# A change to a kernel

A Trainium2 kernel in Tile for eight cores. Each change is traced through the code before it is run; then its result is given, and at the end why.

## The inputs

From the reference program:

~~~python
D_MODEL = 1024
BATCH = 1
SEQ = 512
DEPTH = 1
MEM_LEN = 256
MOBA_HEADS = 8
MOBA_HEAD_DIM = 64
MOBA_BLOCK = 256
MOBA_TOPK = 3
FOX_HEADS = 8
FOX_HEAD_DIM = 64
MEM_HEADS = 4
MEM_HEAD_DIM = 128
Q_BLOCK = 128
ROPE_THETA = 500000.0
ROPE_FRACTION_DIV = 4
N_BRANCHES = 3
D_FF = ((-((-8 * D_MODEL) // 3)) + 255) // 256 * 256
NORM_EPS = 1e-6
MOBA_WIDTH = MOBA_HEADS * MOBA_HEAD_DIM
FOX_WIDTH = FOX_HEADS * FOX_HEAD_DIM
MEM_WIDTH = MEM_HEADS * MEM_HEAD_DIM
IN_SIZES = (MOBA_WIDTH,) * 3 + (FOX_WIDTH,) * 3 + (FOX_HEADS, MEM_WIDTH) + (D_MODEL,) * N_BRANCHES
D_IN = sum(IN_SIZES)
kernel_name = "hybrid_moba_fox_memory_layer"
_drawn_inputs = setup_float32
def setup_float32(seed: int = 0) -> dict:
    key = jax.random.key(0)
    ks = jax.random.split(key, 24)
    L = DEPTH
    def normal(k, shape, scale):
        return jax.random.normal(k, shape, jnp.float32) * scale
    def gain(k, shape):
        return 1.0 + 0.1 * jax.random.normal(k, shape, jnp.float32)
    return {
        "x": normal(ks[0], (BATCH, SEQ, D_MODEL), 1.0),
        "mem": normal(ks[1], (BATCH, MEM_LEN, D_MODEL), 1.0),
        "g_mix": gain(ks[2], (L, D_MODEL)),
        "w_in": normal(ks[3], (L, D_MODEL, D_IN), D_MODEL ** -0.5),
        "b_forget": 4.0 + 0.5 * jax.random.normal(ks[4], (L, FOX_HEADS), jnp.float32),
        "g_q_moba": gain(ks[5], (L, MOBA_HEAD_DIM)),
        "g_k_moba": gain(ks[6], (L, MOBA_HEAD_DIM)),
        "g_q_fox": gain(ks[7], (L, FOX_HEAD_DIM)),
        "g_k_fox": gain(ks[8], (L, FOX_HEAD_DIM)),
        "g_q_mem": gain(ks[9], (L, MEM_HEAD_DIM)),
        "g_k_mem": gain(ks[10], (L, MEM_HEAD_DIM)),
        "g_mem": gain(ks[11], (L, D_MODEL)),
        "w_mem_kv": normal(ks[12], (L, D_MODEL, 2 * MEM_WIDTH), D_MODEL ** -0.5),
        "w_br_moba": normal(ks[13], (L, MOBA_WIDTH, D_MODEL), MOBA_WIDTH ** -0.5),
        "w_br_fox": normal(ks[14], (L, FOX_WIDTH, D_MODEL), FOX_WIDTH ** -0.5),
        "w_br_mem": normal(ks[15], (L, MEM_WIDTH, D_MODEL), MEM_WIDTH ** -0.5),
        "w_out": normal(ks[16], (L, D_MODEL, D_MODEL), D_MODEL ** -0.5),
        "g_ffn": gain(ks[17], (L, D_MODEL)),
        "w_gate": normal(ks[18], (L, D_MODEL, D_FF), D_MODEL ** -0.5),
        "w_up": normal(ks[19], (L, D_MODEL, D_FF), D_MODEL ** -0.5),
        "w_down": normal(ks[20], (L, D_FF, D_MODEL), D_FF ** -0.5),
    }
def setup_float32(seed=0):
    import zlib
    import numpy as np
    out = dict(_drawn_inputs(seed))
    spreads = {}
    factors = {'g_q_moba': 5.983,
     'g_k_moba': 5.891,
     'g_q_fox': 4.584,
     'g_k_fox': 4.977,
     'g_q_mem': 8.0,
     'g_k_mem': 8.0,
     'g_mem': 6.234}
    for name, (base, spread) in spreads.items():
        noise = np.random.default_rng([zlib.crc32(name.encode()), seed]).standard_normal(out[name].shape)
        drawn = base * np.exp(spread * noise) if base else spread * noise
        out[name] = jnp.asarray(drawn.astype(out[name].dtype))
    for name, factor in factors.items():
        out[name] = (out[name] * factor).astype(out[name].dtype)
    return out
def setup_inputs():
    return {k: jnp.asarray(v).astype(jnp.bfloat16) for k, v in setup_float32(0).items()}
~~~

## The kernel

This version passes the check below. Lines that stand in the diff are not repeated here, as marked.

~~~python
from contextlib import ExitStack
import ml_dtypes
import numpy as np
from concourse import mybir, bass
bf = mybir.dt.bfloat16
f32 = mybir.dt.float32
AF = mybir.ActivationFunctionType
OP = mybir.AluOpType
AX = mybir.AxisListType
G = [list(range(8))]
ALL = ("core_a", "core_b", "hbm")
EPS = 1e-6
def input_shard_spec():
    return {
        "w_br_moba": (None, None, ALL),
        "w_br_fox": (None, None, ALL),
        "w_br_mem": (None, None, ALL),
        "w_out": (None, None, ALL),
        "w_gate": (None, None, ALL),
        "w_up": (None, None, ALL),
# ... lines 21 to 26 stand in the diff
    out = outs[0]
    pid = nc.sync.partition_id()
    pidv = nc.vector.partition_id()
    S.preload_act_table_set("natural_log_exp_and_others")
    def after(a, *bs):
        for b in bs:
            tc.add_manual_dep(a.ins, b.ins.name, mybir.DependencyInfo(mybir.DependencyClass.NoSync, mybir.DependencyReason.DATA),
                              reason="engine order")
    ii = np.arange(128)
    cb = np.zeros((128, 5, 128), np.float32)
    cb[:, 0] = np.eye(128)
    cb[:, 1] = (ii[:, None] <= ii[None, :]) * -1.0
    cb[:, 2] = -1.0
    cb[:, 3] = (ii[None, :] > ii[:, None]) * -1e30
    cb[:, 4] = 2 * np.eye(128)
    inv = 1.0 / (500000.0 ** (np.arange(8) * 2.0 / 16))
    ang = (np.arange(512)[:, None] * inv[None, :])
    cf = np.zeros((128, 2, 4, 16), np.float32)
    for t in range(4):
        a = ang[t * 128:(t + 1) * 128]
        cf[:, 0, t] = np.concatenate([np.cos(a), np.cos(a)], 1)
        cf[:, 1, t] = np.concatenate([np.sin(a), -np.sin(a)], 1)
    cbd = nc.inline_tensor(cb.reshape(128, 640).astype(ml_dtypes.bfloat16))
    cfd = nc.inline_tensor(cf.reshape(128, 128))
    es = ExitStack()
    sb = es.enter_context(tc.sbuf_pool(name="sb", bufs=1))
    wk = es.enter_context(tc.sbuf_pool(name="wk", bufs=2))
    pbig = es.enter_context(tc.psum_pool(name="pbig", bufs=2))
    ptp = es.enter_context(tc.psum_pool(name="ptp", bufs=3))
    py = es.enter_context(tc.psum_pool(name="py", bufs=1))
    yall = [sb.tile([128, 8, 256], bf, name=f"yall{c}") for c in range(2)]
    ycall = sb.tile([128, 8, 256], bf, name="ycall")
    mall = [sb.tile([128, 8, 256], bf, name=f"ma{c}") for c in range(2)]
    x2all = [sb.tile([128, 8, 256], bf, name=f"xa{c}") for c in range(2)]
    drs = [sb.tile([128, 8, 128], bf, name=f"dr{rt}") for rt in range(4)]
    fas = [sb.tile([128, 8, 128], bf, name=f"fa{rt}") for rt in range(4)]
    every = [*yall, ycall, *mall, *x2all, *drs, *fas]
    cc = es.enter_context(tc.collective(replica_groups=G, shared_outs=[e[:] for e in every], sems=len(every)))
    left = list(cc.sems)
    def bcast(dst, src, pat, kind="repeat"):
        r = left.pop(0)
        inc = cc.remote_dma_broadcast_einops(dst, src, remote_sem=r, **{kind: pat})
        cc.wait_inc(r, inc, acquire=[dst])
    cbt = sb.tile([128, 5, 128], bf, name="cbt")
    S.dma_start(out=cbt[:].rearrange("p a b -> p (a b)"), in_=cbd[:, :])
# ... lines 72 to 92 stand in the diff
    S.dma_start(out=grope[:, 0, :], in_=ins["g_q_moba"][0:1, 0:16].to_broadcast([128, 16]))
    S.dma_start(out=grope[:, 1, :], in_=ins["g_k_moba"][0:1, 0:16].to_broadcast([128, 16]))
    grB = sb.tile([10, 128], bf, name="grB")
    P.dma_start(out=grB[0:1, 64:128], in_=ins["g_q_moba"][0:1, :])
    P.dma_start(out=grB[0:1, 0:64], in_=ins["g_q_fox"][0:1, :])
    P.dma_start(out=grB[1:2, 64:128], in_=ins["g_k_moba"][0:1, :])
    P.dma_start(out=grB[1:2, 0:64], in_=ins["g_k_fox"][0:1, :])
    P.dma_start(out=grB[2:10, :], in_=ins["g_ffn"][0].rearrange("(k p) -> k p", p=128))
    gmemb = sb.tile([128, 2, 128], bf, name="gmemb")
    P.dma_start(out=gmemb[:, 0, :], in_=ins["g_q_mem"][0:1, :].to_broadcast([128, 128]))
# ... lines 103 to 118 stand in the diff
                          in_=w[0, :, bass.ds(pid * 128 + 3592 + 1024 * b, 128)].rearrange("(k p) c -> p k c", p=128))
    wbr = sb.tile([128, 8, 128], bf, name="wbr")
    nc.sync.dma_start(out=wbr[64:128], in_=ins["w_br_moba"][0].rearrange("(r d) c -> d r c", d=64))
    nc.sync.dma_start(out=wbr[0:64], in_=ins["w_br_fox"][0].rearrange("(r d) c -> d r c", d=64))
    wbc = sb.tile([128, 4, 128], bf, name="wbc")
    nc.sync.dma_start(out=wbc[:], in_=ins["w_br_mem"][0].rearrange("(r d) c -> d r c", d=128))
    xo = sb.tile([128, 4, 128], bf, name="xo")
    nc.sync.dma_start(out=xo[:], in_=x[0, :, bass.ds(pid * 128, 128)].rearrange("(t p) c -> p t c", p=128))
    wo = sb.tile([128, 8, 128], bf, name="wo")
    nc.sync.dma_start(out=wo[:], in_=ins["w_out"][0].rearrange("(r d) c -> d r c", d=128))
    wgu = sb.tile([128, 2, 8, 352], bf, name="wgu")
    nc.sync.dma_start(out=wgu[:, 0], in_=ins["w_gate"][0].rearrange("(k p) c -> p k c", p=128))
    nc.sync.dma_start(out=wgu[:, 1], in_=ins["w_up"][0].rearrange("(k p) c -> p k c", p=128))
# ... lines 132 to 141 stand in the diff
    V.memset(sel[32:33, :], 1.0)
    cka = sb.tile([33, 512], bf, name="cka")
    V.memset(cka[:], 0.0)
    halfp = sb.tile([128, 1], f32, name="halfp")
    V.memset(halfp[:], -0.5)
    epst = sb.tile([128, 1], f32, name="epst")
# ... lines 148 to 169 stand in the diff
        for tab, k in ((ropeC, 0), (ropeS, 1)):
            P.tensor_tensor(tab[:, :, i, :], cft[:, k, :, :], grope[:, i, :].unsqueeze(1).to_broadcast([128, 4, 16]), OP.mult)
# ... lines 172 to 177 stand in the diff
    def stats(i, src):
        sq = wk.tile([128, 1024], bf, name="sqj")
        S.activation(sq[:], src, AF.Square, accum_out=stat[:, i, 0:1])
    def rstat(i, n):
# ... lines 182 to 402 stand in the diff
    rb = sb.tile([128, 4], bf, name="rb")
    V.tensor_copy(rb[:], stat[:, 0:4, 1])
    rbp = ptp.tile([128, 512], f32, name="rbp", tag="tp")
    for t in range(4):
# ... lines 407 to 414 stand in the diff
        for k in range(8):
# ... lines 416 to 425 stand in the diff
        zc = py.tile([128, 256], f32, name="zc", tag="y")
        for r in range(8):
            for h in range(2):
                T.matmul(z[:, h, 0:256], lhsT=wbr[h * 64:h * 64 + 64, r, :], rhs=yall[c][h * 64:h * 64 + 64, r, :],
                         start=(r == 0), stop=(r == 7))
        for r in range(4):
            T.matmul(zc[:], lhsT=wbc[:, r, :], rhs=ycall[:, 2 * r + c, :], start=(r == 0), stop=(r == 3))
        m = [wk.tile([128, 256], bf, name=f"m{b}") for b in range(3)]
        for b, zz in ((0, z[:, 1, 0:256]), (1, z[:, 0, 0:256]), (2, zc[:])):
            V.scalar_tensor_tensor(m[b][:], th[:, b, c * 256:c * 256 + 256], 1.0, zz, OP.add, OP.mult)
        V.tensor_tensor(m[0][:], m[0][:], m[1][:], OP.add)
# ... lines 437 to 442 stand in the diff
            T.matmul(xp[:, t * 128:t * 128 + 128], lhsT=xo[:, 2 * c + t, :], rhs=id2, start=(t == 0), stop=False)
        for r in range(8):
            T.matmul(xp[:], lhsT=wo[:, r, :], rhs=mall[c][:, r, :], start=False, stop=(r == 7))
# ... lines 446 to 493 stand in the diff
~~~

## The check

Each version is built for the chip and then run in the instruction-level simulator with its race detector on. The run must end, and the outputs must be finite and agree with the reference within bounds. A version can fail by a data race, a semaphore race, a deadlock, NaN or inf, wrong values, a read of memory that it has not written, or a refusal by the build. The simulator fills memory that was never written with NaN and refuses most reads of bytes that still belong to an earlier tile. Tile gives a tile its slot at its first write; tiles of one tag take their slots in the order in which the code first writes them, while other ready work may be reordered; a deadlock over slots is found when the kernel is built.

## Change 1, to the kernel above

~~~diff
--- before.py
+++ after.py
@@ -21,6 +21,9 @@
         "w_down": (None, ALL, None),
     }
 def kernel(tc, ins, outs):
+    with tc.manual_schedule():
+        _body(tc, ins, outs)
+def _body(tc, ins, outs):
     nc = tc.nc
     V, S, P, T = nc.vector, nc.scalar, nc.gpsimd, nc.tensor
     x, mem, w = ins["x"], ins["mem"], ins["w_in"]
@@ -72,21 +75,36 @@
     idb, tri, triones, msk, id2 = cbt[:, 0, :], cbt[:, 1, :], cbt[:, 1:3, :], cbt[:, 3, :], cbt[:, 4, :]
     m1 = cbt[:, 2, :]
     xs = [sb.tile([128, 1024], bf, name=f"xs{t}") for t in range(4)]
-    for t in (0, 1):
+    ms = [sb.tile([128, 1024], bf, name=f"ms{t}") for t in range(2)]
+    wq = sb.tile([128, 8, 386], bf, name="wq")
+    wmk = sb.tile([128, 8, 128], bf, name="wmk")
+    wmv = sb.tile([128, 8, 128], bf, name="wmv")
+    wc = sb.tile([128, 8, 128], bf, name="wc")
+    h2 = pid // 2
+    def cols(src, o, n):
+        return src[0, :, bass.ds(o, n)].rearrange("(k p) c -> p k c", p=128)
+    def load_x(t):
         nc.sync.dma_start(out=xs[t][:], in_=x[0, 128 * t:128 * t + 128, :])
+    def load_m(t):
+        nc.sync.dma_start(out=ms[t][:], in_=mem[0, 128 * t:128 * t + 128, :])
+    load_x(0)
+    nc.sync.dma_start(out=wmk[:], in_=cols(ins["w_mem_kv"], h2 * 128, 128))
+    for b in range(2):
+        for j in range(3):
+            nc.sync.dma_start(out=wq[:, :, (1 - b) * 192 + j * 64:(1 - b) * 192 + j * 64 + 64],
+                              in_=cols(w, pid * 64 + (b * 3 + j) * 512, 64))
+        if b == 0:
+            nc.sync.dma_start(out=wq[:, :, 384:385], in_=cols(w, pid + 3072, 1))
+    load_x(1)
+    nc.sync.dma_start(out=wc[:], in_=cols(w, h2 * 128 + 3080, 128))
+    load_x(2)
+    load_m(0)
+    load_x(3)
+    load_m(1)
+    nc.sync.dma_start(out=wmv[:], in_=cols(ins["w_mem_kv"], h2 * 128 + 512, 128))
     grA = sb.tile([16, 128], bf, name="grA")
     S.dma_start(out=grA[0:8, :], in_=ins["g_mix"][0].rearrange("(k p) -> k p", p=128))
     S.dma_start(out=grA[8:16, :], in_=ins["g_mem"][0].rearrange("(k p) -> k p", p=128))
-    wq = sb.tile([128, 8, 386], bf, name="wq")
-    for b in range(2):
-        for j in range(3):
-            nc.sync.dma_start(
-                out=wq[:, :, (1 - b) * 192 + j * 64:(1 - b) * 192 + j * 64 + 64],
-                in_=w[0, :, bass.ds(pid * 64 + (b * 3 + j) * 512, 64)].rearrange("(k p) c -> p k c", p=128))
-        if b == 0:
-            nc.sync.dma_start(out=wq[:, :, 384:385], in_=w[0, :, bass.ds(pid + 3072, 1)].rearrange("(k p) c -> p k c", p=128))
-    for t in (2, 3):
-        nc.sync.dma_start(out=xs[t][:], in_=x[0, 128 * t:128 * t + 128, :])
     cft = sb.tile([128, 2, 4, 16], f32, name="cft")
     S.dma_start(out=cft[:].rearrange("p a b c -> p (a b c)"), in_=cfd[:, :])
     grope = sb.tile([128, 2, 16], bf, name="grope")
@@ -103,16 +121,6 @@
     P.dma_start(out=gmemb[:, 1, :], in_=ins["g_k_mem"][0:1, :].to_broadcast([128, 128]))
     bfo = sb.tile([128, 1], bf, name="bfo")
     nc.sync.dma_start(out=bfo[:], in_=ins["b_forget"][0:1, bass.ds(pid, 1)].to_broadcast([128, 1]))
-    h2 = pid // 2
-    wmk = sb.tile([128, 8, 128], bf, name="wmk")
-    wmv = sb.tile([128, 8, 128], bf, name="wmv")
-    wc = sb.tile([128, 8, 128], bf, name="wc")
-    ms = [sb.tile([128, 1024], bf, name=f"ms{t}") for t in range(2)]
-    nc.sync.dma_start(out=wmk[:], in_=ins["w_mem_kv"][0, :, bass.ds(h2 * 128, 128)].rearrange("(k p) c -> p k c", p=128))
-    nc.sync.dma_start(out=wc[:], in_=w[0, :, bass.ds(h2 * 128 + 3080, 128)].rearrange("(k p) c -> p k c", p=128))
-    for t in range(2):
-        nc.sync.dma_start(out=ms[t][:], in_=mem[0, 128 * t:128 * t + 128, :])
-    nc.sync.dma_start(out=wmv[:], in_=ins["w_mem_kv"][0, :, bass.ds(h2 * 128 + 512, 128)].rearrange("(k p) c -> p k c", p=128))
     wg = sb.tile([128, 8, 384], bf, name="wg")
     for b in range(3):
         nc.sync.dma_start(out=wg[:, :, b * 128:b * 128 + 128],
@@ -132,10 +140,10 @@
     wdn = sb.tile([128, 3, 1024], bf, name="wdn")
     nc.sync.dma_start(out=wdn[:, 0:2, :], in_=ins["w_down"][0, 0:256, :].rearrange("(k p) c -> p k c", p=128))
     nc.sync.dma_start(out=wdn[0:96, 2, :], in_=ins["w_down"][0, 256:352, :])
+    wz = sb.tile([128, 512], bf, name="wz")
+    V.memset(wz[:], 0.0)
     ones = sb.tile([128, 1], bf, name="ones")
     V.memset(ones[:], 1.0)
-    wz = sb.tile([128, 512], bf, name="wz")
-    V.memset(wz[:], 0.0)
     sel = sb.tile([33, 128], bf, name="sel")
     V.memset(sel[:], 0.0)
     V.memset(sel[0:1, :], 1.0)
@@ -148,22 +156,15 @@
     V.memset(epst[:], EPS)
     one1 = sb.tile([128, 1], f32, name="one1")
     V.memset(one1[:], 1.0)
-    dummy = pbig.tile([128, 2, 512], f32, name="big")
-    for i in range(16):
-        T.matmul(dummy[:, i % 2, :], lhsT=wz[:, 0:128], rhs=wz[:], start=True, stop=True)
+    def warm(n):
+        d = py.tile([128, 512], f32, name="dummy", tag="y")
+        for _ in range(n):
+            T.matmul(d[:], lhsT=wz[:, 0:128], rhs=wz[:], start=True, stop=True)
+    warm(9)
     gT = sb.tile([128, 26], f32, name="gT")
     gps = py.tile([128, 16], bf, name="gps", tag="y")
     T.transpose(gps[:], grA[:], idb[0:16, 0:16])
     V.tensor_copy(gT[:, 0:16], gps[:])
-    gps2 = py.tile([128, 10], bf, name="gps2", tag="y")
-    T.transpose(gps2[:], grB[:], idb[0:10, 0:10])
-    V.tensor_copy(gT[:, 16:26], gps2[:])
-    gqc = sb.tile([128, 1], f32, name="gqc")
-    V.tensor_scalar(gqc[:], gT[:, 16:17], 0.125, None, OP.mult)
-    V.memset(gqc[64:80, :], 0.125)
-    gkc = sb.tile([128, 1], f32, name="gkc")
-    V.tensor_copy(gkc[:], gT[:, 17:18])
-    V.memset(gkc[64:80, :], 1.0)
     ropeC = sb.tile([128, 4, 2, 16], f32, name="ropeC")
     ropeS = sb.tile([128, 4, 2, 16], f32, name="ropeS")
     for i in range(2):
@@ -172,6 +173,8 @@
     gqk = sb.tile([128, 128], f32, name="gqk")
     P.tensor_tensor(gqk[:], gmemb[:, 0, :], gmemb[:, 1, :], OP.mult)
     P.tensor_scalar(gqk[:], gqk[:], 128 ** -0.5, None, OP.mult)
+    gqc = sb.tile([128, 1], f32, name="gqc")
+    gkc = sb.tile([128, 1], f32, name="gkc")
     stat = sb.tile([128, 8, 3], f32, name="stat")
     xT = sb.tile([128, 4, 8, 128], bf, name="xT")
     mT = sb.tile([128, 2, 8, 128], bf, name="mT")
@@ -182,221 +185,314 @@
         V.tensor_scalar(stat[:, i:i + n, 2], stat[:, i:i + n, 0], EPS / 1024, EPS * EPS, OP.mult, OP.add)
         S.activation(stat[:, i:i + n, 1], stat[:, i:i + n, 0], AF.Ln, bias=epst[:], scale=1.0 / 1024)
         S.activation(stat[:, i:i + n, 1], stat[:, i:i + n, 1], AF.Exp, scale=-0.5)
-    def transp(dst, src):
+    def transp(dst, src, on_act):
         tp = ptp.tile([128, 8, 128], bf, name="tp")
         for k in range(8):
             T.transpose(tp[:, k, :], src[:, k * 128:k * 128 + 128], idb)
-        S.copy(dst[:, 0:4, :], tp[:, 0:4, :])
-        V.tensor_copy(dst[:, 4:8, :], tp[:, 4:8, :])
-    for t in (0, 1):
-        transp(xT[:, t], xs[t])
-        stats(t, xs[t][:])
-    rstat(0, 2)
-    gTb = sb.tile([128, 8], bf, name="gTb")
-    V.tensor_copy(gTb[:], gps[:, 0:8])
-    for o, n in ((192, 64), (256, 64), (320, 64), (384, 1), (0, 64), (64, 64), (128, 64)):
-        V.tensor_tensor(wq[:, :, o:o + n], wq[:, :, o:o + n], gTb[:].unsqueeze(2).to_broadcast([128, 8, n]), OP.mult)
+        if on_act:
+            S.copy(dst, tp[:])
+        else:
+            V.tensor_copy(dst, tp[:])
     qT = [sb.tile([128, 2, 128], bf, name=f"qT{t}") for t in range(2)]
     kT = sb.tile([128, 4, 128], bf, name="kT")
     vv = [sb.tile([128, 2, 64], bf, name=f"vv{t}") for t in range(4)]
     lfh = sb.tile([128, 4], bf, name="lfh")
     lfl = sb.tile([128, 4], bf, name="lfl")
-    def proj(p):
-        pj = pbig.tile([128, 2, 512], f32, name="big")
-        for i in range(2):
+    ymf = [sb.tile([128, 256], bf, name=f"ymf{c}") for c in range(2)]
+    def heads(pj, i):
+        return pj[:, i, 0:384].rearrange("p (b c) -> p b c", b=2)
+    class Pair:
+        def __init__(self, p):
+            self.p = p
+            self.pj = pbig.tile([128, 2, 512], f32, name="big")
+        def proj(self, i):
             for k in range(8):
-                T.matmul(pj[:, i, 0:385], lhsT=xT[:, 2 * p + i, k, :], rhs=wq[:, k, 0:385], start=(k == 0), stop=(k == 7))
-        sq = wk.tile([128, 8, 64], f32, name="sqq")
-        ss = wk.tile([128, 2, 4], f32, name="ss")
-        qk = wk.tile([128, 2, 2, 2, 64], bf, name="qk")
-        S.activation(sq[:].rearrange("p (t b s) d -> p t b (s d)", t=2, b=2),
-                     pj[:, :, 0:384].rearrange("p t (b c) -> p t b c", b=2)[:, :, :, 0:128], AF.Square)
-        V.tensor_reduce(ss[:].rearrange("p t a -> p (t a)"), sq[:], axis=AX.X, op=OP.add)
-        V.scalar_tensor_tensor(ss[:], ss[:], 1.0 / 64, stat[:, 2 * p:2 * p + 2, 2].unsqueeze(2).to_broadcast([128, 2, 4]),
-                               OP.mult, OP.add)
-        sc = wk.tile([128, 2, 4], f32, name="sc")
-        S.activation(sc[:], ss[:], AF.Ln)
-        S.activation(sc[:], sc[:], AF.Exp, scale=-0.5)
-        for i in range(2):
-            V.tensor_tensor(qk[:, i].rearrange("p s b d -> p b s d"),
-                            pj[:, i, 0:384].rearrange("p (b c) -> p b c", b=2)[:, :, 0:128].rearrange("p b (s d) -> p b s d", s=2),
-                            sc[:, i].rearrange("p (b s) -> p b s", b=2).unsqueeze(3).to_broadcast([128, 2, 2, 64]), OP.mult)
-        ra = wk.tile([128, 2, 2, 2, 16], f32, name="ra")
-        xr = qk[:, :, :, 1, 0:16]
-        V.tensor_tensor(ra[:, 0], xr, ropeC[:, 2 * p:2 * p + 2], OP.mult)
-        V.tensor_tensor(ra[:, 1], xr, ropeS[:, 2 * p:2 * p + 2], OP.mult)
-        V.tensor_tensor(qk[:, :, :, 1, 0:8], ra[:, 0, :, :, 0:8], ra[:, 1, :, :, 8:16], OP.add)
-        V.tensor_tensor(qk[:, :, :, 1, 8:16], ra[:, 0, :, :, 8:16], ra[:, 1, :, :, 0:8], OP.add)
-        tq = ptp.tile([128, 2, 2, 128], bf, name="tq", tag="tp")
-        for s in range(2):
+                T.matmul(self.pj[:, i, 0:385], lhsT=xT[:, 2 * self.p + i, k, :], rhs=wq[:, k, 0:385],
+                         start=(k == 0), stop=(k == 7))
+        def norm(self):
+            p, pj = self.p, self.pj
+            ps = slice(2 * p, 2 * p + 2)
+            sq = wk.tile([128, 8, 64], f32, name="sqq")
+            ss = wk.tile([128, 2, 4], f32, name="ss")
+            S.activation(sq[:].rearrange("p (t b s) d -> p t b (s d)", t=2, b=2),
+                         pj[:, :, 0:384].rearrange("p t (b c) -> p t b c", b=2)[:, :, :, 0:128], AF.Square)
+            V.tensor_reduce(ss[:].rearrange("p t a -> p (t a)"), sq[:], axis=AX.X, op=OP.add)
+            V.scalar_tensor_tensor(ss[:], ss[:], 1.0 / 64, stat[:, ps, 2].unsqueeze(2).to_broadcast([128, 2, 4]), OP.mult, OP.add)
+            self.sc = wk.tile([128, 2, 4], f32, name="sc")
+            S.activation(self.sc[:], ss[:], AF.Ln)
+            S.activation(self.sc[:], self.sc[:], AF.Exp, scale=-0.5)
+            self.z = wk.tile([128, 2], f32, name="z")
+            self.fa = wk.tile([128, 2], f32, name="fa")
+            V.tensor_tensor(self.z[:], pj[:, :, 384], stat[:, ps, 1], OP.mult)
+            V.tensor_tensor(self.z[:], self.z[:], bfo[:].to_broadcast([128, 2]), OP.add)
+            V.scalar_tensor_tensor(self.fa[:], self.z[:], -1.0, self.z[:], OP.mult, OP.min)
+        def scale(self):
+            p, pj, sc = self.p, self.pj, self.sc
+            self.qk = qk = wk.tile([128, 2, 2, 2, 64], bf, name="qk")
             for i in range(2):
-                T.transpose(tq[:, s, i, :], qk[:, i, s].rearrange("p b d -> p (b d)"), idb)
-        S.activation(qT[p][:], tq[:, 0], AF.Copy, scale=gqc[:])
-        V.tensor_scalar(kT[:, 2 * p:2 * p + 2, :], tq[:, 1], gkc[:], None, OP.mult)
-        z = wk.tile([128, 2], f32, name="z")
-        fa = wk.tile([128, 2], f32, name="fa")
-        V.tensor_tensor(z[:], pj[:, :, 384], stat[:, 2 * p:2 * p + 2, 1], OP.mult)
-        V.tensor_tensor(z[:], z[:], bfo[:].to_broadcast([128, 2]), OP.add)
-        V.scalar_tensor_tensor(fa[:], z[:], -1.0, z[:], OP.mult, OP.min)
-        S.activation(fa[:], fa[:], AF.Exp)
-        S.activation(fa[:], fa[:], AF.Ln, bias=one1[:])
-        V.scalar_tensor_tensor(fa[:], z[:], 0.0, fa[:], OP.min, OP.subtract)
-        V.tensor_copy(lfh[:, 2 * p:2 * p + 2], fa[:])
-        V.tensor_tensor(lfl[:, 2 * p:2 * p + 2], fa[:], lfh[:, 2 * p:2 * p + 2], OP.subtract)
-        for i in range(2):
-            S.activation(vv[2 * p + i][:], pj[:, i, 0:384].rearrange("p (b c) -> p b c", b=2)[:, :, 128:192], AF.Copy,
-                         scale=stat[:, 2 * p + i, 1:2])
-        ck = py.tile([33, 2, 128], f32, name="ck", tag="y")
-        steps = [(t_, m1, 2) for t_ in range(2 * p)] + [(2 * p, None, 2), (2 * p + 1, tri, 1)]
-        n = 0
-        for t_, rhs, wd in steps:
-            for l in (lfh, lfl):
-                lhs = l[:, t_:t_ + 1].to_broadcast([128, 33])
-                if rhs is None:
-                    T.matmul(ck[:], lhsT=lhs, rhs=triones, start=(n == 0), stop=False)
-                elif wd == 2:
-                    T.matmul(ck[:], lhsT=lhs, rhs=rhs.unsqueeze(1).to_broadcast([128, 2, 128]), start=(n == 0), stop=False)
+                V.tensor_tensor(qk[:, i].rearrange("p s b d -> p b s d"),
+                                heads(pj, i)[:, :, 0:128].rearrange("p b (s d) -> p b s d", s=2),
+                                sc[:, i].rearrange("p (b s) -> p b s", b=2).unsqueeze(3).to_broadcast([128, 2, 2, 64]), OP.mult)
+            ra = wk.tile([128, 2, 2, 2, 16], f32, name="ra")
+            xr = qk[:, :, :, 1, 0:16]
+            V.tensor_tensor(ra[:, 0], xr, ropeC[:, 2 * p:2 * p + 2], OP.mult)
+            V.tensor_tensor(ra[:, 1], xr, ropeS[:, 2 * p:2 * p + 2], OP.mult)
+            V.tensor_tensor(qk[:, :, :, 1, 0:8], ra[:, 0, :, :, 0:8], ra[:, 1, :, :, 8:16], OP.add)
+            V.tensor_tensor(qk[:, :, :, 1, 8:16], ra[:, 0, :, :, 8:16], ra[:, 1, :, :, 0:8], OP.add)
+            S.activation(self.fa[:], self.fa[:], AF.Exp)
+            S.activation(self.fa[:], self.fa[:], AF.Ln, bias=one1[:])
+            for i in range(2):
+                S.activation(vv[2 * p + i][:], heads(pj, i)[:, :, 128:192], AF.Copy, scale=stat[:, 2 * p + i, 1:2])
+        def turn(self):
+            p, qk, fa, z = self.p, self.qk, self.fa, self.z
+            tk = ptp.tile([128, 2, 128], bf, name="tk", tag="tp")
+            tq = ptp.tile([128, 2, 128], bf, name="tq", tag="tp")
+            for s, d in ((1, tk), (0, tq)):
+                for i in range(2):
+                    T.transpose(d[:, i, :], qk[:, i, s].rearrange("p b d -> p (b d)"), idb)
+            V.scalar_tensor_tensor(fa[:], z[:], 0.0, fa[:], OP.min, OP.subtract)
+            V.tensor_copy(lfh[:, 2 * p:2 * p + 2], fa[:])
+            V.tensor_tensor(lfl[:, 2 * p:2 * p + 2], fa[:], lfh[:, 2 * p:2 * p + 2], OP.subtract)
+            V.tensor_scalar(kT[:, 2 * p:2 * p + 2, :], tk[:], gkc[:], None, OP.mult)
+            S.activation(qT[p][:], tq[:], AF.Copy, scale=gqc[:])
+        def cums(self):
+            p = self.p
+            ck = py.tile([33, 2, 128], f32, name="ck", tag="y")
+            n = 0
+            for t_ in range(2 * p + 2):
+                for l in (lfh, lfl):
+                    lhs = l[:, t_:t_ + 1].to_broadcast([128, 33])
+                    if t_ < 2 * p:
+                        T.matmul(ck[:], lhsT=lhs, rhs=m1.unsqueeze(1).to_broadcast([128, 2, 128]), start=(n == 0), stop=False)
+                    elif t_ == 2 * p:
+                        T.matmul(ck[:], lhsT=lhs, rhs=triones, start=(n == 0), stop=False)
+                    else:
+                        T.matmul(ck[:, 1, :], lhsT=lhs, rhs=tri, start=False, stop=(l is lfl))
+                    n += 1
+            c0 = slice(256 * p, 256 * p + 256)
+            ckf = ck[:].rearrange("p a b -> p (a b)")
+            tb = wk.tile([33, 256], bf, name="tb")
+            S.copy(tb[32:33], ckf[32:33])
+            S.copy(cka[0:1, c0], ckf[0:1])
+            V.tensor_tensor(cka[32:33, c0], ckf[32:33], tb[32:33], OP.subtract)
+    class Attn:
+        def __init__(self, t):
+            self.t, self.n = t, 128 * (t + 1)
+        def scores(self):
+            t, n = self.t, self.n
+            self.s = s = pbig.tile([128, 2, 512], f32, name="big")
+            for h in range(2):
+                T.matmul(s[:, h, 0:n], lhsT=qT[t // 2][h * 64:h * 64 + 64, t % 2, :],
+                         rhs=kT[h * 64:h * 64 + 64, 0:t + 1, :].rearrange("p a b -> p (a b)"), start=True, stop=False)
+            for h in range(2):
+                T.matmul(s[:, h, n - 128:n], lhsT=idb, rhs=msk, start=False, stop=(h == 1))
+            T.matmul(s[:, 0, 0:n], lhsT=sel[:], rhs=cka[:, 0:n], start=False, stop=True)
+        def soft(self):
+            n, s = self.n, self.s
+            nm = wk.tile([128, 2], f32, name="nm")
+            V.tensor_reduce(nm[:], s[:, :, 0:n], axis=AX.X, op=OP.max, negate=True)
+            rs = wk.tile([128, 2], f32, name="rs")
+            self.pr = wk.tile([128, 2, 512], bf, name="pr")
+            for h in range(2):
+                S.activation(self.pr[:, h, 0:n], s[:, h, 0:n], AF.Exp, bias=nm[:, h:h + 1], accum_out=rs[:, h:h + 1])
+            self.rs = rs
+        def diag(self):
+            ri = wk.tile([128, 2], f32, name="ri")
+            V.reciprocal(ri[:], self.rs[:])
+            self.dg = wk.tile([128, 2, 128], bf, name="dg")
+            for h in range(2):
+                V.tensor_scalar(self.dg[:, h, :], idb, ri[:, h:h + 1], None, OP.mult)
+        def turn(self):
+            t = self.t
+            self.pts = [wk.tile([128, 4, 128], bf, name=f"pts{h}") for h in range(2)]
+            for h in range(2):
+                pt = ptp.tile([128, 4, 128], f32, name="pt", tag="tp")
+                for j in range(t + 1):
+                    T.matmul(pt[:, j, :], lhsT=self.pr[:, h, j * 128:j * 128 + 128], rhs=self.dg[:, h, :], start=True, stop=True)
+                if h == 0:
+                    S.copy(self.pts[h][:, 0:t + 1, :], pt[:, 0:t + 1, :])
                 else:
-                    T.matmul(ck[:, 1, :], lhsT=lhs, rhs=rhs, start=False, stop=(l is lfl))
-                n += 1
-        c0 = slice(256 * p, 256 * p + 256)
-        ckf = ck[:].rearrange("p a b -> p (a b)")
-        tb = wk.tile([33, 256], bf, name="tb")
-        S.copy(cka[0:1, c0], ckf[0:1])
-        S.copy(tb[32:33], ckf[32:33])
-        V.tensor_tensor(cka[32:33, c0], ckf[32:33], tb[32:33], OP.subtract)
-    proj(0)
-    for t in (2, 3):
-        transp(xT[:, t], xs[t])
-        stats(t, xs[t][:])
-    rstat(2, 2)
-    proj(1)
-    ymf = [sb.tile([128, 256], bf, name=f"ymf{c}") for c in range(2)]
-    last_exp = []
-    def attn(t):
-        n = 128 * (t + 1)
-        s = pbig.tile([128, 2, 512], f32, name="big")
-        for h in range(2):
-            T.matmul(s[:, h, 0:n], lhsT=qT[t // 2][h * 64:h * 64 + 64, t % 2, :],
-                     rhs=kT[h * 64:h * 64 + 64, 0:t + 1, :].rearrange("p a b -> p (a b)"), start=True, stop=False)
-        T.matmul(s[:, 0, 0:n], lhsT=sel[:], rhs=cka[:, 0:n], start=False, stop=False)
-        for h in range(2):
-            T.matmul(s[:, h, n - 128:n], lhsT=idb, rhs=msk, start=False, stop=True)
-        nm = wk.tile([128, 2], f32, name="nm")
-        V.tensor_reduce(nm[:], s[:, :, 0:n], axis=AX.X, op=OP.max, negate=True)
-        rs = wk.tile([128, 2], f32, name="rs")
-        pr = wk.tile([128, 2, 512], bf, name="pr")
-        for h in range(2):
-            last_exp.append(S.activation(pr[:, h, 0:n], s[:, h, 0:n], AF.Exp, bias=nm[:, h:h + 1], accum_out=rs[:, h:h + 1]))
-        ri = wk.tile([128, 2], f32, name="ri")
-        V.reciprocal(ri[:], rs[:])
-        dg = wk.tile([128, 2, 128], bf, name="dg")
-        for h in range(2):
-            V.tensor_scalar(dg[:, h, :], idb, ri[:, h:h + 1], None, OP.mult)
-        y = py.tile([128, 128], f32, name="y")
-        for h in range(2):
-            pt = ptp.tile([128, 4, 128], f32, name="pt", tag="tp")
-            for j in range(t + 1):
-                T.matmul(pt[:, j, :], lhsT=pr[:, h, j * 128:j * 128 + 128], rhs=dg[:, h, :], start=True, stop=True)
-            pts = wk.tile([128, 4, 128], bf, name=f"pts{h}")
-            if h == 0:
-                S.copy(pts[:, 0:t + 1, :], pt[:, 0:t + 1, :])
-            else:
-                V.tensor_copy(pts[:, 0:t + 1, :], pt[:, 0:t + 1, :])
-            for j in range(t + 1):
-                T.matmul(y[h * 64:h * 64 + 64, :], lhsT=vv[j][:, h, :], rhs=pts[:, j, :], start=(j == 0), stop=(j == t))
-        V.tensor_copy(ymf[t // 2][:, (t % 2) * 128:(t % 2) * 128 + 128], y[:])
+                    V.tensor_copy(self.pts[h][:, 0:t + 1, :], pt[:, 0:t + 1, :])
+        def pv(self):
+            t = self.t
+            y = py.tile([128, 128], f32, name="y")
+            for h in range(2):
+                for j in range(t + 1):
+                    T.matmul(y[h * 64:h * 64 + 64, :], lhsT=vv[j][:, h, :], rhs=self.pts[h][:, j, :], start=(j == 0), stop=(j == t))
+            V.tensor_copy(ymf[t // 2][:, (t % 2) * 128:(t % 2) * 128 + 128], y[:])
     wkl = sb.tile([128, 8, 128], bf, name="wkl")
     wcl = sb.tile([128, 8, 128], bf, name="wcl")
     wkh = sb.tile([128, 8, 128], bf, name="wkh")
     wch = sb.tile([128, 8, 128], bf, name="wch")
     xhT = sb.tile([128, 2, 8, 128], bf, name="xhT")
     ftmp = sb.tile([128, 8, 128], f32, name="ftmp")
-    for src, go, hi, lo in ((wmk, 8, wkh, wkl), (wc, 0, wch, wcl)):
-        P.tensor_tensor(ftmp[:], src[:], gT[:, go:go + 8].unsqueeze(2).to_broadcast([128, 8, 128]), OP.mult)
-        for k in range(8):
-            V.tensor_scalar(hi[:, k, :], src[:, k, :], gT[:, go + k:go + k + 1], None, OP.mult)
+    def fold(src, go, hi, lo):
+        gb = gT[:, go:go + 8].unsqueeze(2).to_broadcast([128, 8, 128])
+        if lo is None:
+            P.tensor_tensor(hi[:], src[:], gb, OP.mult)
+            return
+        P.tensor_tensor(ftmp[:], src[:], gb, OP.mult)
+        P.tensor_copy(hi[:], ftmp[:])
         P.tensor_tensor(lo[:], ftmp[:], hi[:], OP.subtract)
     hv = pidv % 2
     mv = sb.tile([128, 2, 128], bf, name="mv")
-    qkc = sb.tile([128, 2, 4, 128], bf, name="qkc")
-    def memproj():
-        V.tensor_copy(xhT[:], xT[:, bass.ds(hv * 2, 2)])
-        V.tensor_copy(stat[:, 6:8, :], stat[:, bass.ds(hv * 2, 2), :])
-        for t in range(2):
-            transp(mT[:, t], ms[t])
-            stats(4 + t, ms[t][:])
-        rstat(4, 2)
-        for k in range(8):
-            V.tensor_scalar(wmv[:, k, :], wmv[:, k, :], gT[:, 8 + k:9 + k], None, OP.mult)
-        pj = pbig.tile([128, 2, 4, 128], f32, name="bigm", tag="big")
-        for i in (2, 3, 0, 1):
+    qkh = sb.tile([128, 4, 128], bf, name="qkh")
+    qkl = sb.tile([128, 4, 128], bf, name="qkl")
+    kqh = sb.tile([128, 4, 128], bf, name="kqh")
+    kql = sb.tile([128, 4, 128], bf, name="kql")
+    yc = sb.tile([128, 256], bf, name="yc")
+    class Mem:
+        def start(self):
+            self.pj = pbig.tile([128, 2, 4, 128], f32, name="bigm", tag="big")
+        def proj(self, i):
             src, hi, lo = (xhT[:, i - 2], wch, wcl) if i > 1 else (mT[:, i], wkh, wkl)
             for k in range(8):
-                T.matmul(pj[:, 0, i, :], lhsT=src[:, k, :], rhs=hi[:, k, :], start=(k == 0), stop=False)
-                T.matmul(pj[:, 0, i, :], lhsT=src[:, k, :], rhs=lo[:, k, :], start=False, stop=(k == 7))
-        for i in range(2):
+                T.matmul(self.pj[:, 0, i, :], lhsT=src[:, k, :], rhs=hi[:, k, :], start=(k == 0), stop=False)
+                T.matmul(self.pj[:, 0, i, :], lhsT=src[:, k, :], rhs=lo[:, k, :], start=False, stop=(k == 7))
+        def projv(self, i):
             for k in range(8):
-                T.matmul(pj[:, 1, i, :], lhsT=mT[:, i, k, :], rhs=wmv[:, k, :], start=(k == 0), stop=(k == 7))
-        sq = wk.tile([128, 4, 128], f32, name="sqm")
-        S.activation(sq[:], pj[:, 0], AF.Square)
-        ss = wk.tile([128, 4], f32, name="ssm")
-        V.tensor_reduce(ss[:], sq[:], axis=AX.X, op=OP.add)
-        V.scalar_tensor_tensor(ss[:], ss[:], 1.0 / 128, stat[:, 4:8, 2], OP.mult, OP.add)
-        sc = wk.tile([128, 4], f32, name="scm")
-        S.activation(sc[:], ss[:], AF.Ln)
-        S.activation(sc[:], sc[:], AF.Exp, scale=-0.5)
-        qf = wk.tile([128, 4, 128], f32, name="qf")
-        for i in range(2):
-            V.scalar_tensor_tensor(qf[:, i], pj[:, 0, i], sc[:, i:i + 1], gqk[:], OP.mult, OP.mult)
-        V.tensor_tensor(qf[:, 2:4], pj[:, 0, 2:4], sc[:, 2:4].unsqueeze(2).to_broadcast([128, 2, 128]), OP.mult)
-        for i in range(2):
-            S.activation(mv[:, i], pj[:, 1, i], AF.Copy, scale=stat[:, 4 + i, 1:2])
-        S.copy(qkc[:, 0], qf[:])
-        V.tensor_tensor(qkc[:, 1], qf[:], qkc[:, 0], OP.subtract)
-    yc = sb.tile([128, 256], bf, name="yc")
-    def memattn():
-        tk = ptp.tile([128, 2, 4, 128], bf, name="tk", tag="tp")
-        for l in range(2):
-            for i in range(4):
-                T.transpose(tk[:, l, i, :], qkc[:, l, i, :], idb)
-        kq = sb.tile([128, 2, 4, 128], bf, name="kq")
-        S.copy(kq[:, 0], tk[:, 0])
-        V.tensor_copy(kq[:, 1], tk[:, 1])
-        s = pbig.tile([128, 2, 512], f32, name="big")
-        for t in range(2):
-            for n, (a, b) in enumerate(((0, 0), (1, 0), (0, 1))):
-                T.matmul(s[:, t, 0:256], lhsT=kq[:, a, 2 + t, :], rhs=kq[:, b, 0:2, :].rearrange("p a b -> p (a b)"),
-                         start=(n == 0), stop=(n == 2))
-        nm = wk.tile([128, 2], f32, name="nm")
-        V.tensor_reduce(nm[:], s[:, :, 0:256], axis=AX.X, op=OP.max, negate=True)
-        pr = wk.tile([128, 2, 256], bf, name="prm")
-        rs = wk.tile([128, 2], f32, name="rs")
-        for t in range(2):
-            last_exp.append(S.activation(pr[:, t], s[:, t, 0:256], AF.Exp, bias=nm[:, t:t + 1], accum_out=rs[:, t:t + 1]))
-        ri = wk.tile([128, 2], f32, name="ri")
-        V.reciprocal(ri[:], rs[:])
-        dg = wk.tile([128, 2, 128], bf, name="dg")
-        for t in range(2):
-            V.tensor_scalar(dg[:, t, :], idb, ri[:, t:t + 1], None, OP.mult)
-        pt = ptp.tile([128, 2, 256], f32, name="ptm", tag="tp")
-        for t in range(2):
+                T.matmul(self.pj[:, 1, i, :], lhsT=mT[:, i, k, :], rhs=wmv[:, k, :], start=(k == 0), stop=(k == 7))
+        def norm(self):
+            pj = self.pj
+            sq = wk.tile([128, 4, 128], f32, name="sqm")
+            S.activation(sq[:], pj[:, 0], AF.Square)
+            ss = wk.tile([128, 4], f32, name="ssm")
+            V.tensor_reduce(ss[:], sq[:], axis=AX.X, op=OP.add)
+            V.scalar_tensor_tensor(ss[:], ss[:], 1.0 / 128, stat[:, 4:8, 2], OP.mult, OP.add)
+            sc = wk.tile([128, 4], f32, name="scm")
+            S.activation(sc[:], ss[:], AF.Ln)
+            S.activation(sc[:], sc[:], AF.Exp, scale=-0.5)
+            self.sc = sc
+        def split(self):
+            pj, sc = self.pj, self.sc
+            qf = wk.tile([128, 4, 128], f32, name="qf")
+            for i in range(2):
+                V.scalar_tensor_tensor(qf[:, i], pj[:, 0, i], sc[:, i:i + 1], gqk[:], OP.mult, OP.mult)
+            V.tensor_tensor(qf[:, 2:4], pj[:, 0, 2:4], sc[:, 2:4].unsqueeze(2).to_broadcast([128, 2, 128]), OP.mult)
+            S.copy(qkh[:], qf[:])
+            V.tensor_tensor(qkl[:], qf[:], qkh[:], OP.subtract)
+            for i in range(2):
+                S.activation(mv[:, i], pj[:, 1, i], AF.Copy, scale=stat[:, 4 + i, 1:2])
+        def turn(self):
+            th_ = ptp.tile([128, 4, 128], bf, name="th_", tag="tp")
+            tl_ = ptp.tile([128, 4, 128], bf, name="tl_", tag="tp")
+            for d, s_ in ((th_, qkh), (tl_, qkl)):
+                for i in range(4):
+                    T.transpose(d[:, i, :], s_[:, i, :], idb)
+            S.copy(kqh[:], th_[:])
+            V.tensor_copy(kql[:], tl_[:])
+        def scores(self):
+            self.s = s = pbig.tile([128, 2, 512], f32, name="big")
+            for t in range(2):
+                for n, (a, b) in enumerate(((kqh, kqh), (kqh, kql), (kql, kqh))):
+                    T.matmul(s[:, t, 0:256], lhsT=a[:, 2 + t, :], rhs=b[:, 0:2, :].rearrange("p a b -> p (a b)"),
+                             start=(n == 0), stop=(n == 2))
+        def soft(self):
+            s = self.s
+            nm = wk.tile([128, 2], f32, name="nm")
+            V.tensor_reduce(nm[:], s[:, :, 0:256], axis=AX.X, op=OP.max, negate=True)
+            self.pr = wk.tile([128, 2, 256], bf, name="prm")
+            self.rs = rs = wk.tile([128, 2], f32, name="rs")
+            for t in range(2):
+                S.activation(self.pr[:, t], s[:, t, 0:256], AF.Exp, bias=nm[:, t:t + 1], accum_out=rs[:, t:t + 1])
+        def out(self):
+            ri = wk.tile([128, 2], f32, name="ri")
+            V.reciprocal(ri[:], self.rs[:])
+            dg = wk.tile([128, 2, 128], bf, name="dg")
+            for t in range(2):
+                V.tensor_scalar(dg[:, t, :], idb, ri[:, t:t + 1], None, OP.mult)
+            pt = ptp.tile([128, 2, 256], f32, name="ptm", tag="tp")
+            for t in range(2):
+                for j in range(2):
+                    T.matmul(pt[:, j, t * 128:t * 128 + 128], lhsT=self.pr[:, t, j * 128:j * 128 + 128], rhs=dg[:, t, :],
+                             start=True, stop=True)
+            pts = wk.tile([128, 2, 256], bf, name="ptsm")
+            V.tensor_copy(pts[:], pt[:])
+            y = py.tile([128, 256], f32, name="ym", tag="y")
             for j in range(2):
-                T.matmul(pt[:, j, t * 128:t * 128 + 128], lhsT=pr[:, t, j * 128:j * 128 + 128], rhs=dg[:, t, :], start=True, stop=True)
-        pts = wk.tile([128, 2, 256], bf, name="ptsm")
-        V.tensor_copy(pts[:], pt[:])
-        y = py.tile([128, 256], f32, name="ym", tag="y")
-        for j in range(2):
-            T.matmul(y[:], lhsT=mv[:, j], rhs=pts[:, j, :], start=(j == 0), stop=(j == 1))
-        V.tensor_copy(yc[:], y[:])
-    attn(0)
-    attn(1)
+                T.matmul(y[:], lhsT=mv[:, j], rhs=pts[:, j, :], start=(j == 0), stop=(j == 1))
+            V.tensor_copy(yc[:], y[:])
+    fold(wmk, 8, wkh, wkl)
+    transp(xT[:, 0], xs[0], True)
+    stats(0, xs[0][:])
+    warm(14)
+    gps2 = py.tile([128, 10], bf, name="gps2", tag="y")
+    T.transpose(gps2[:], grB[:], idb[0:10, 0:10])
+    V.tensor_copy(gT[:, 16:26], gps2[:])
+    V.tensor_scalar(gqc[:], gT[:, 16:17], 0.125, None, OP.mult)
+    V.memset(gqc[64:80, :], 0.125)
+    V.tensor_copy(gkc[:], gT[:, 17:18])
+    V.memset(gkc[64:80, :], 1.0)
+    for k in range(8):
+        V.tensor_scalar(wq[:, k, :], wq[:, k, :], gT[:, k:k + 1], None, OP.mult)
+    fold(wc, 0, wch, wcl)
+    pa = Pair(0)
+    pa.proj(0)
+    transp(xT[:, 1], xs[1], True)
+    stats(1, xs[1][:])
+    pa.proj(1)
+    rstat(0, 2)
+    transp(xT[:, 2], xs[2], False)
+    transp(mT[:, 0], ms[0], False)
+    pa.norm()
+    stats(2, xs[2][:])
+    pb = Pair(1)
+    pb.proj(0)
+    pa.scale()
+    transp(xT[:, 3], xs[3], True)
+    stats(3, xs[3][:])
+    pa.turn()
+    pb.proj(1)
+    rstat(2, 2)
+    pa.cums()
+    V.tensor_copy(xhT[:], xT[:, bass.ds(hv * 2, 2)])
+    V.tensor_copy(stat[:, 6:8, :], stat[:, bass.ds(hv * 2, 2), :])
+    transp(mT[:, 1], ms[1], False)
+    pb.norm()
+    a0, a1, a2, a3 = [Attn(t) for t in range(4)]
+    a0.scores()
+    a0.soft()
+    pb.scale()
+    fold(wmv, 8, wmv, None)
+    stats(4, ms[0][:])
+    stats(5, ms[1][:])
+    a1.scores()
+    a0.diag()
+    a1.soft()
+    pb.turn()
+    rstat(4, 2)
+    a0.turn()
+    a1.diag()
+    pb.cums()
+    a0.pv()
+    a1.turn()
+    m = Mem()
+    m.start()
+    m.proj(0)
+    m.proj(1)
+    a2.scores()
+    a2.soft()
+    a1.pv()
     bcast(yall[0][:], ymf[0][:], "R p f -> S p R f")
-    memproj()
-    attn(2)
-    attn(3)
+    m.proj(2)
+    m.proj(3)
+    m.projv(0)
+    m.projv(1)
+    a2.diag()
+    m.norm()
+    a2.turn()
+    a3.scores()
+    m.split()
+    a3.soft()
+    a2.pv()
+    m.turn()
+    a3.diag()
+    a3.turn()
+    m.scores()
+    m.soft()
+    a3.pv()
     bcast(yall[1][:], ymf[1][:], "R p f -> S p R f")
-    memattn()
+    m.out()
     bcast(ycall[:], yc[:], "R p f -> S p R f")
     for k in range(8):
         V.tensor_scalar(wg[:, k, :], wg[:, k, :], gT[:, k:k + 1], None, OP.mult)
@@ -407,8 +503,7 @@
         T.matmul(rbp[:, t * 128:t * 128 + 128], lhsT=rb[:, t:t + 1].to_broadcast([128, 128]), rhs=idb, start=True, stop=True)
     rbc = sb.tile([128, 512], f32, name="rbc")
     V.tensor_copy(rbc[:], rbp[:])
-    pre = S.preload_act_table_set("silu_and_others")
-    after(pre, *last_exp)
+    S.preload_act_table_set("silu_and_others")
     th = sb.tile([128, 3, 512], bf, name="th")
     for b in range(3):
         ga = ptp.tile([128, 512], f32, name="ga", tag="tp")
@@ -416,10 +511,7 @@
             T.matmul(ga[:], lhsT=wg[:, k, b * 128:b * 128 + 128], rhs=xT[:, :, k, :], start=(k == 0), stop=(k == 7))
         gs = wk.tile([128, 512], bf, name="gs")
         V.tensor_tensor(gs[:], ga[:], rbc[:], OP.mult)
-        after(S.activation(th[:, b, :], gs[:], AF.Tanh, scale=0.5), pre)
-    for i in range(2):
-        for k in range(8):
-            V.tensor_scalar(wgu[:, i, k, :], wgu[:, i, k, :], gT[:, 18 + k:19 + k], None, OP.mult)
+        S.activation(th[:, b, :], gs[:], AF.Tanh, scale=0.5)
     x2o = [sb.tile([128, 256], bf, name=f"x2o{c}") for c in range(2)]
     for c in range(2):
         z = pbig.tile([128, 2, 512], f32, name="big")
@@ -437,6 +529,9 @@
         mg = wk.tile([128, 256], bf, name="mg")
         V.tensor_tensor(mg[:], m[0][:], m[2][:], OP.add)
         bcast(mall[c][:], mg[:], "R p f -> S p R f")
+    for i in range(2):
+        for k in range(8):
+            V.tensor_scalar(wgu[:, i, k, :], wgu[:, i, k, :], gT[:, 18 + k:19 + k], None, OP.mult)
     for c in range(2):
         xp = ptp.tile([128, 256], f32, name="xp", tag="tp")
         for t in range(2):
@@ -446,48 +541,65 @@
         S.activation(x2o[c][:], xp[:], AF.Copy, scale=0.5)
         bcast(x2all[c][:], x2o[c][:], "R p f -> S p R f")
     FF = ((0, 128), (128, 128), (256, 96))
-    for rt in range(4):
-        c, t = rt // 2, rt % 2
-        xa = x2all[c]
-        rsl = slice(t * 128, t * 128 + 128)
+    rsl = [slice((rt % 2) * 128, (rt % 2) * 128 + 128) for rt in range(4)]
+    st = [dict() for _ in range(4)]
+    r2 = sb.tile([128, 4], f32, name="r2")
+    def up(rt):
+        xa = x2all[rt // 2]
         sq = wk.tile([128, 8, 128], bf, name="sq2")
-        V.tensor_tensor(sq[:], xa[:, :, rsl], xa[:, :, rsl], OP.mult)
+        V.tensor_tensor(sq[:], xa[:, :, rsl[rt]], xa[:, :, rsl[rt]], OP.mult)
         gu = pbig.tile([128, 2, 512], f32, name="big")
         for i in range(2):
             for k in range(8):
-                T.matmul(gu[:, i, 0:352], lhsT=xa[:, k, rsl], rhs=wgu[:, i, k, :], start=(k == 0), stop=(k == 7))
-        ssp = ptp.tile([128, 1], f32, name="ssp", tag="tp")
-        for k in range(8):
-            T.matmul(ssp[:], lhsT=sq[:, k, :], rhs=ones[:], start=(k == 0), stop=(k == 7))
-        r2 = wk.tile([128, 1], f32, name="r2")
-        V.tensor_scalar(r2[:], ssp[:], 1.0 / 1024, EPS, OP.mult, OP.add)
-        P.tensor_tensor(r2[:], r2[:], halfp[:], OP.pow)
+                T.matmul(gu[:, i, 0:352], lhsT=xa[:, k, rsl[rt]], rhs=wgu[:, i, k, :], start=(k == 0), stop=(k == 7))
+            if i == 0:
+                ssp = py.tile([128, 1], f32, name="ssp", tag="y")
+                for k in range(8):
+                    T.matmul(ssp[:], lhsT=sq[:, k, :], rhs=ones[:], start=(k == 0), stop=(k == 7))
+                V.tensor_scalar(r2[:, rt:rt + 1], ssp[:], 1.0 / 1024, EPS, OP.mult, OP.add)
+                P.tensor_tensor(r2[:, rt:rt + 1], r2[:, rt:rt + 1], halfp[:], OP.pow)
         sg = wk.tile([128, 352], bf, name="sg")
-        after(S.activation(sg[:], gu[:, 0, 0:352], AF.Silu, scale=r2[:]), pre)
-        act = wk.tile([128, 352], bf, name="act")
-        V.scalar_tensor_tensor(act[:], gu[:, 1, 0:352], r2[:], sg[:], OP.mult, OP.mult)
+        S.activation(sg[:], gu[:, 0, 0:352], AF.Silu, scale=r2[:, rt:rt + 1])
+        st[rt]["act"] = act = wk.tile([128, 352], bf, name="act")
+        V.scalar_tensor_tensor(act[:], gu[:, 1, 0:352], r2[:, rt:rt + 1], sg[:], OP.mult, OP.mult)
+    def down(rt):
+        act = st[rt]["act"]
         ta = ptp.tile([128, 3, 128], bf, name="ta", tag="tp")
         for i, (o, n) in enumerate(FF):
             T.transpose(ta[0:n, i, :], act[:, o:o + n], idb)
         aT = wk.tile([128, 3, 128], bf, name="aT")
-        V.tensor_copy(aT[:, 0:2, :], ta[:, 0:2, :])
+        S.copy(aT[:, 0:2, :], ta[:, 0:2, :])
         S.copy(aT[0:96, 2, :], ta[0:96, 2, :])
-        dn = pbig.tile([128, 2, 512], f32, name="big")
         for hh in range(2):
+            dn = ptp.tile([128, 512], f32, name="dn", tag="tp")
             for i, (o, n) in enumerate(FF):
-                T.matmul(dn[:, hh, :], lhsT=aT[0:n, i, :], rhs=wdn[0:n, i, hh * 512:hh * 512 + 512], start=(i == 0), stop=(i == 2))
-        db = wk.tile([128, 8, 128], bf, name="db")
-        S.copy(db[:, 0:4, :].rearrange("p a b -> p (a b)"), dn[:, 0, :])
-        V.tensor_copy(db[:, 4:8, :].rearrange("p a b -> p (a b)"), dn[:, 1, :])
-        dr = drs[rt]
-        bcast(dr[:], db[:], "R p S f -> S p R f", "rearrange")
+                T.matmul(dn[:], lhsT=aT[0:n, i, :], rhs=wdn[0:n, i, hh * 512:hh * 512 + 512], start=(i == 0), stop=(i == 2))
+            if hh == 0:
+                db = wk.tile([128, 8, 128], bf, name="db")
+                S.copy(db[:, 0:4, :].rearrange("p a b -> p (a b)"), dn[:])
+            else:
+                V.tensor_copy(db[:, 4:8, :].rearrange("p a b -> p (a b)"), dn[:])
+        bcast(drs[rt][:], db[:], "R p S f -> S p R f", "rearrange")
+    def fin(rt):
         fo = py.tile([128, 128], f32, name="fo", tag="y")
-        T.matmul(fo[:], lhsT=x2o[c][:, rsl], rhs=idb, start=True, stop=False)
+        T.matmul(fo[:], lhsT=x2o[rt // 2][:, rsl[rt]], rhs=idb, start=True, stop=False)
         for r in range(8):
-            T.matmul(fo[:], lhsT=idb, rhs=dr[:, r, :], start=False, stop=(r == 7))
+            T.matmul(fo[:], lhsT=idb, rhs=drs[rt][:, r, :], start=False, stop=(r == 7))
         fs = wk.tile([128, 128], bf, name="fs")
         V.tensor_copy(fs[:], fo[:])
-        fa_ = fas[rt]
-        bcast(fa_[:], fs[:], "R p f -> S p R f")
-        nc.sync.dma_start(out=out[0, rt * 128:rt * 128 + 128, :], in_=fa_[:].rearrange("p a b -> p (a b)"))
+        bcast(fas[rt][:], fs[:], "R p f -> S p R f")
+        nc.sync.dma_start(out=out[0, rt * 128:rt * 128 + 128, :], in_=fas[rt][:].rearrange("p a b -> p (a b)"))
+    warm(6)
+    up(0)
+    up(1)
+    down(0)
+    up(2)
+    down(1)
+    fin(0)
+    up(3)
+    down(2)
+    fin(1)
+    down(3)
+    fin(2)
+    fin(3)
     es.close()
~~~

### Trace

1. The hunks, in order.
 - `kernel` wraps `_body` in `tc.manual_schedule()`.
 - The loads on `nc.sync` are reordered, including `wq`, `wmk`, `wmv`, `wc`, `xs`, `ms`. `wq` keeps shape `[128, 8, 386]`.
 - `wz` is filled before `ones`. `dummy` moves from `pbig` to `py` tag "y" inside `warm`.
 - `gps2`, `gqc`, `gkc` move later, and `gTb` goes away.
 - `proj`, `attn`, `memproj`, `memattn` become the staged classes `Pair`, `Attn`, `Mem`. The fold of `wq` becomes eight whole-row instructions.
 - `qkc`/`kq` split into `qkh`, `qkl`, `kqh`, `kql`.
 - `after` edges on the table preload go. The `wgu` fold moves after the `mall` broadcasts.
 - The FFN becomes `up`, `down`, `fin`. `ssp` moves to "y", `dn` to "tp", and `r2` to an `sb` tile of four columns.

2. PSUM space. `pbig` holds two tiles of `[128, 2, 512]` f32, 4 KiB each, so 4 banks. `ptp` holds three tiles of at most 2 KiB, so 3 banks; the new `dn` `[128, 512]` f32 is 2 KiB exactly. `py` holds one; the new `dummy` is 2 KiB. The sum is 8 banks, the chip's count.

3. Could written order close a cycle over the "big" slots? First writes run pa, pb, a0, a1, m, a2, a3, m.scores, then z.
 - pa's last read is the `vv` copy in `pa.scale()`, which precedes `a0.scores()`.
 - pb's last read is in `pb.scale()`, before `a1.scores()`.
 - `m.proj(0)` takes the slot of pb, whose last read is in `pb.scale()`.
 - `a2.scores()` follows `a1.soft()`, and `a3.scores()` follows `a2.soft()`.
 - `m.scores()` needs pj's slot or a3's; pj's last reads are in `m.split()`, earlier.
 - In the FFN each `gu` is finished inside its own `up`.
 Every needed release stands earlier in the text, so no wait points forward.

4. "tp" and "y". `Pair.turn` opens `tk` and `tq` together, `Mem.turn` opens `th_` and `tl_`, and `down` runs `ta`, `dn`, `dn` over three slots; each group is read within its own method. "y" has one slot. `dummy` has no reader, so its accessors are the matmuls alone; then `gps`, `dummy`, `gps2`, `ck`, `ck`, four `y`, `ym`, two `zc`, `dummy`, `ssp`, `fo`. `gps` was formerly read late into `gTb`; that read is gone, and the fold now reads `gT[:, 0:16]`. Each is drained before its successor's first write.

5. `wk` with two slots per tag.
 - `rs`: a1 takes its slot after `a0.diag()`; a2 needs a0's; a3 comes after `a2.diag()`; `m.soft()` comes after `a3.diag()`.
 - `pr`: `a2.soft()` follows `a0.turn()` and `a1.turn()`.
 - `pts0`/`pts1`: `a2.turn()` follows `a0.pv()` and `a1.pv()`.
 - `act`: `up(2)` follows `down(0)`, and `up(3)` follows `down(1)`.
 No third holder ever precedes a release.

6. Accumulation groups. In `Attn.scores` bank 0 gets the QK matmul with `start=True`, then the mask, then `sel` with `stop=True`; bank 1 gets QK and then the mask with `stop=(h == 1)`. One group is open per bank, with no second start inside it. In `Mem.proj`, four column groups share bank 0, but each finishes its sixteen matmuls before the next `start`. The PSUM page of the Trainium skill says that `first_mm` clears bits, not data, so a finished group's values survive. In `ck`, for p=1 the first step is `t_=0` with `n == 0`, covering both halves; the last, `t_=3`, uses `ck[:, 1, :]`. The sums are unchanged.

7. Who writes the bytes that the stages read?
 - `pa.norm()` reads `stat[:, 0:2, 2]`, set by `rstat(0, 2)`; `pb.norm()` comes after `rstat(2, 2)`.
 - `xhT` and `stat[:, 6:8]` are copied after `transp(xT[:, 3], ...)` and `rstat(2, 2)`.
 - `m.norm()` comes after `rstat(4, 2)`.
 - `gqc` and `gkc` are set before `pa.turn()`.
 - `a0.scores()` reads `cka[:, 0:128]`, set by `pa.cums()`; a2 and a3 come after `pb.cums()`.
 - In `Mem.scores` the three products are hi·hi, hi·lo, lo·hi, as before in other order.

8. The `wq` fold. The loop is `V.tensor_scalar(wq[:, k, :], wq[:, k, :], gT[:, k:k + 1], None, OP.mult)`. Each trip k = 0..7 reads columns 0..385 of row k. Does something write all 386?
 - The loads go to `(1 - b) * 192 + j * 64`: for b=0, columns 192..255, 256..319, 320..383; for b=1, columns 0..63, 64..127, 128..191.
 - The forget load goes to `wq[:, :, 384:385]`, column 384 only.
 - Column 385 has no load and no memset under any name.
 The old fold listed `(384, 1)` as its last piece, and so stopped at 385.

9. Is column 385 harmless because nothing uses it? `Pair.proj` takes `rhs=wq[:, k, 0:385]`, so the NaN there stays out of the projections and cannot reach `out`. Yet the VectorE instruction itself reads 128 partitions × one bf16 at column 385 that no instruction ever wrote. `wq` is an `sb` tile with its own name and `bufs=1`, so no earlier tile supplied those bytes. The read occurs at k=0 on every schedule. The check lists a read of memory not written as a failure, whatever the final values.

10. The remaining places.
 - `fold` for `wmv` passes `lo=None` and multiplies on GpSimd, SBUF to SBUF, legal. `ftmp` is reused by the second fold; Tile orders that write after the reads.
 - No GpSimd operand lies in PSUM: `P.tensor_tensor(r2[...])` works on SBUF after VectorE has moved `ssp` out.
 - The new small tiles replace `qkc` and `kq` byte for byte: 4 × 1 KiB against 2 × 2 KiB.
 - Without the `after` edges, the silu preload stands after every Exp in the text; an order on ScalarE under `manual_schedule` rests on the builder, and no printed line contradicts it.
 - The broadcasts keep one semaphore each. The count is 2+1+2+2+4+4 = 15, matching `every`.

11. Weighing. Slots, banks and groups close on the lines quoted. One fault is certain on every schedule and is met early, before `pa.proj(0)`: the whole-row fold reads `wq[:, k, 385]`, which is never written. Its NaN does not travel to `out`, so wrong or non-finite outputs are not the expected form. The forecast is a failure by a read of unwritten memory in the first `wq` fold.

Verdict before the run: it reads memory that it has not written, or goes out of bounds (chance of passing: 10 in 100).

### Result

The version read memory that it had not written, or went out of bounds.

~~~text
concourse.bass_interp.WorkerFailure: Worker process crashed during simulation: 1 (exit code 1), 2 (exit code 1), 3 (exit code 1), 4 (exit code 1), 5 (exit code 1), 6 (exit code 1), 7 (exit code 1), 8 (exit code 1)
Worker 1 raised RuntimeError: Attempt to read data for sbuf tensor wq_144 (id: 28) accessed memory that's partially uninitialized
(The other workers' errors are in this exception's `raised`, and on stderr.)
~~~

## Trying a fix

Steps 8 and 9 of the trace already found this fault. The message's tensor wq_144, "partially uninitialized", is `wq` of shape [128, 8, 386]: the loads end at column 384, and the whole-row fold reads column 385. All eight workers fail alike. Bounding the fold to 0:385 keeps the eight-instruction form.

~~~diff
--- before.py
+++ after.py
@@ -425,5 +425,5 @@
     V.memset(gkc[64:80, :], 1.0)
     for k in range(8):
-        V.tensor_scalar(wq[:, k, :], wq[:, k, :], gT[:, k:k + 1], None, OP.mult)
+        V.tensor_scalar(wq[:, k, 0:385], wq[:, k, 0:385], gT[:, k:k + 1], None, OP.mult)
     fold(wc, 0, wch, wcl)
     pa = Pair(0)
~~~

The patched fold reads and writes columns 0 to 384, all of them loaded, and `Pair.proj` reads `0:385`, so nothing touches column 385 any more. No slot, byte or semaphore count changes. The risk left is a second fault behind the first: written order under `manual_schedule`, the waits over the single "y" slot, or the later stages, none of which the failing run reached. The trace found those closed. Chance of passing: 77 in 100.

The patched version passed the check.

The run confirms the cause: with the fold at `0:385` the check passes, though the patched version was not run on a chip. The unwritten column is no longer read, so the patch cures the fault and gives up only the padding column of the fold. "All eight workers fail alike" goes too far: the error's text is printed for Worker 1 alone. "None of which the failing run reached" is too wide as well: the copies out of `gps` and `gps2`, which wait over the "y" slot, stand on VectorE before the failed fold, and a deadlock over slots would have stopped the build. "The trace found those closed" is false of the silu preload's order, which step 10 left to the builder.

## Why change 1 failed

The rule that decides the case, that unwritten bytes may as a rule not be read, comes from the check. The passing kernel had a tile of the same width; its list of seven pieces protected it, since the one that reaches furthest, `(384, 1)`, ends where the loads end. No other printed read goes beyond that.

On a chip the stray value would be scaled in its own column and never used, as VectorE works element by element here, so only the checker objects (not run).

The trace in hindsight. Steps 8 and 9 decided it. Step 4 is false in its list of "y" holders: "two `zc`, `dummy`, `ssp`, `fo`" gives one `ssp` and one `fo`, where the code makes four of each, and it says "Each is drained" although `dummy` has no reader, as the same step notes. Its `gT[:, 0:16]` is also too wide for the `wq` fold, which reads only `gT[:, 0:8]`. Step 8 is wrong that `(384, 1)` was the last piece listed: it is the fourth of seven, though it does reach the highest column. The open doubt of step 10, the order of the silu preload without its `after` edges, is not settled by the patched version passing the check: the order written under `tc.manual_schedule()` settles it.

To carry over. When a fold made of column pieces becomes one whole-row instruction, compare the columns that the instruction reads, padding included, with those that some load, memset or other instruction has written, even where later readers stop short of it.
